# A change to a kernel

A Trainium2 kernel in Tile for eight cores. Each change is traced through the code before it is run; then its result is given, and at the end why.

## The inputs

From the reference program:

~~~python
D_MODEL = 1024
BATCH = 1
SEQ = 256
DEPTH = 2
HG_HEADS = 4
HG_DK = 128
HG_DV = 128
HG_WIDTH = HG_HEADS * HG_DV
HG_CHUNK = 64
DA_HEADS = 4
DA_HEAD_DIM = 64
DA_V_DIM = 2 * DA_HEAD_DIM
DA_WIDTH = DA_HEADS * DA_V_DIM
Q_BLOCK = 128
D_FF = 2816
N_EXPERTS = 8
TOP_K = 2
D_FF_EXPERT = 3584
N_DENSE = (DEPTH + 1) // 2
N_MOE = DEPTH // 2
ADA_CHUNKS = 6
EPS = 1e-6
IN_SIZES = (HG_HEADS * HG_DK, HG_HEADS * HG_DK, HG_WIDTH, HG_WIDTH,
            DA_HEADS * 2 * DA_HEAD_DIM, DA_HEADS * 2 * DA_HEAD_DIM, DA_WIDTH,
            D_MODEL, D_MODEL)
D_IN = sum(IN_SIZES)
kernel_name = "hybrid_hgrn2_diffattn_moe_adaln"
_drawn_inputs = setup_float32
def setup_float32(seed: int = 0) -> dict:
    key = jax.random.key(0)
    ks = jax.random.split(key, 24)
    f32 = jnp.float32
    D = D_MODEL
    def nrm(k, shape, scale):
        return jax.random.normal(k, shape, f32) * scale
    def gain(k, shape):
        return 1.0 + 0.05 * jax.random.normal(k, shape, f32)
    return {
        "x": nrm(ks[0], (BATCH, SEQ, D), 1.0),
        "c": nrm(ks[1], (BATCH, D), 1.0),
        "ada_w": nrm(ks[2], (DEPTH, D, ADA_CHUNKS * D), 0.5 * D ** -0.5),
        "ada_b": nrm(ks[3], (DEPTH, ADA_CHUNKS * D), 0.02),
        "norm_mix_g": gain(ks[4], (DEPTH, D)),
        "norm_ffn_g": gain(ks[5], (DEPTH, D)),
        "w_in": nrm(ks[6], (DEPTH, D, D_IN), D ** -0.5),
        "hgrn_lb_logits": nrm(ks[7], (DEPTH, HG_HEADS * HG_DK), 0.5),
        "hgrn_norm_g": gain(ks[8], (DEPTH, HG_DV)),
        "da_qnorm_g": gain(ks[9], (DEPTH, DA_HEAD_DIM)),
        "da_knorm_g": gain(ks[10], (DEPTH, DA_HEAD_DIM)),
        "da_lambda": nrm(ks[11], (DEPTH, 4, DA_HEAD_DIM), 0.1),
        "da_subln_g": gain(ks[12], (DEPTH, DA_V_DIM)),
        "w_branch_a": nrm(ks[13], (DEPTH, HG_WIDTH, D), HG_WIDTH ** -0.5),
        "w_branch_b": nrm(ks[14], (DEPTH, DA_WIDTH, D), DA_WIDTH ** -0.5),
        "w_out": nrm(ks[15], (DEPTH, D, D), D ** -0.5),
        "ffn_w1": nrm(ks[16], (N_DENSE, D, D_FF), D ** -0.5),
        "ffn_w3": nrm(ks[17], (N_DENSE, D, D_FF), D ** -0.5),
        "ffn_w2": nrm(ks[18], (N_DENSE, D_FF, D), D_FF ** -0.5),
        "moe_router": nrm(ks[19], (N_MOE, D, N_EXPERTS), D ** -0.5),
        "moe_w1": nrm(ks[20], (N_MOE, N_EXPERTS, D, D_FF_EXPERT), D ** -0.5),
        "moe_w3": nrm(ks[21], (N_MOE, N_EXPERTS, D, D_FF_EXPERT), D ** -0.5),
        "moe_w2": nrm(ks[22], (N_MOE, N_EXPERTS, D_FF_EXPERT, D), D_FF_EXPERT ** -0.5),
    }
def setup_float32(seed=0):
    import zlib
    import numpy as np
    out = dict(_drawn_inputs(seed))
    spreads = {}
    factors = {'hgrn_norm_g': 4.492,
     'da_qnorm_g': 5.262,
     'da_knorm_g': 4.406,
     'da_lambda': 2.669,
     'da_subln_g': 4.607}
    for name, (base, spread) in spreads.items():
        noise = np.random.default_rng([zlib.crc32(name.encode()), seed]).standard_normal(out[name].shape)
        drawn = base * np.exp(spread * noise) if base else spread * noise
        out[name] = __import__('jax').numpy.asarray(drawn.astype(out[name].dtype))
    for name, factor in factors.items():
        out[name] = (out[name] * factor).astype(out[name].dtype)
    return out
def setup_inputs():
    return {k: jnp.asarray(v).astype(jnp.bfloat16) for k, v in setup_float32(0).items()}
~~~

## The kernel

This version passes the check below. Parts that the changes do not touch are left out, as marked.

~~~python
import math
import numpy as np
import ml_dtypes
import concourse.bass as bass
from concourse import mybir
G8 = [list(range(8))]
BF = mybir.dt.bfloat16
FH = mybir.dt.float16
F32 = mybir.dt.float32
I32 = mybir.dt.int32
A = mybir.ActivationFunctionType
O = mybir.AluOpType
X = mybir.AxisListType.X
CORES = ("core_a", "core_b", "hbm")
EPS = 1e-6
NEG = -1e30
LV = [256, 128, 64, 32, 16, 8, 4, 2]
RING = 15
SET_LN = "natural_log_exp_and_others"
SET_SILU = "silu_and_others"
def input_shard_spec():
    return {
# ... lines 23 to 61 left out
def kernel(tc, ins, outs):
    nc = tc.nc
    V, S, P, T = nc.vector, nc.scalar, nc.gpsimd, nc.tensor
# ... lines 65 to 69 left out
    with tc.sbuf_pool(name="cst", bufs=1) as cst, \
# ... lines 71 to 74 left out
        def psum(dt=F32):
            return pp.tile([128, 512 if dt == F32 else 1024], dt, name="psb", tag="psb")
        warm_tile = ppw.tile([128, 512], F32, name="warm")
        keep = tc.keep_in_program_order
        def warm(n, marker=None, prev=None):
            for i in range(n):
                m = keep(T.matmul(warm_tile[:], cB[:, 0:128], cB[:, 0:512], start=True, stop=True))
                if i == 0 and prev is not None:
                    order_only(m, prev)
                if i == 0 and marker is not None:
                    after(m, marker)
        def after(inst, marker):
            if marker is not None:
                tc.add_manual_dep(inst.ins, marker.ins.name, mybir.DependencyInfo(mybir.DependencyClass.Sync, mybir.DependencyReason.DATA),
                                  reason="weight stream pacing")
        acts, pend = [], []
        def order_only(inst, prev):
            tc.add_manual_dep(inst.ins, prev.ins.name, mybir.DependencyInfo(mybir.DependencyClass.NoSync, mybir.DependencyReason.SCHED_ONLY),
                              reason="activation table order")
        def act(*a, **kw):
            inst = S.activation(*a, **kw)
            for p in pend:
                order_only(inst, p)
            acts.append(inst)
            if len(acts) > 3:
                pend.clear()
            return inst
        def table(name):
            inst = S.preload_act_table_set(name)
            for p in acts[-10:]:
                order_only(inst, p)
            acts.clear()
            pend[:] = [inst]
# ... lines 108 to 110 left out
        def done(*keys):
            consumed.update(keys)
        def ring(key):
            if key not in ring_tiles:
                order.append(key)
                ring_tiles[key] = rg.tile([128, 4096], BF, name="ring", tag="ring")
            return ring_tiles[key]
        def kp(ap):
            return ap.rearrange("(k p) c -> p k c", p=128)
        def view(key, n, c, off=0):
            return ring(key)[:, off:off + n * c].rearrange("p (k c) -> p k c", c=c)
        pieces = []
        def piece(key, off, n, c, src, parts=128):
            pieces.append((key, off, n, c, src, parts))
        def add_ada(l):
            src = kp(ins["ada_w"][l])
            for h in range(2):
                piece(f"ada{l}{h}", 0, 4, 768, src[:, 4 * h:4 * h + 4])
        def add_win(l):
            src = kp(ins["w_in"][l])
            base = (pid % 4) * 128 + (pid // 4) * 2048
            for j in (1, 0, 2, 3):
                piece(f"wA{l}", 1024 * j, 8, 128, src[:, :, bass.ds(base + 512 * j, 128)])
            for j in range(2):
                piece(f"wB{l}", 1024 * j, 8, 128, src[:, :, bass.ds(pid * 128 + 3584 + 1024 * j, 128)])
        def add_out(l):
            piece(f"wB{l}", 2048, 4, 128, kp(ins["w_branch_a"][l]))
            piece(f"wB{l}", 2560, 4, 128, kp(ins["w_branch_b"][l]))
            piece(f"wB{l}", 3072, 8, 128, ins["w_out"][l].rearrange("(p k) c -> p k c", k=8))
        def add_gu(c):
            for nm, w in (("g", "moe_w1"), ("u", "moe_w3")):
                for h in range(4):
                    piece(f"{nm}{c}", 1024 * h, 2, 512, kp(ins[w][0, 0])[:, 2 * h:2 * h + 2, 512 * c:512 * c + 512])
# ... lines 144 to 160 left out
        def stream(us, marker=None):
            while ptr[0] < len(pieces):
                key, off, k, c, src, parts = pieces[ptr[0]]
                us -= k * max(c * 2, 512) * parts / 360e3
                if us < 0 or key not in ring_tiles and len(order) >= RING and order[len(order) - RING] not in consumed:
                    return
                ptr[0] += 1
                dst = view(key, k, c, off)
                if parts < 128:
                    dst = dst[0:parts]
                after(nc.sync.dma_start(out=dst, in_=src), marker)
        table(SET_LN)
        crow = cst.tile([8, 128], BF, name="crow")
        rows = cst.tile([128, 128], BF, name="rows")
        V.memset(rows[:], 0.0)
        cB = cst.tile([128, 708], BF, name="cB")
        cP = cst.tile([128, 392], BF, name="cP")
# ... lines 178 to 180 left out
        R_AB, R_NM, R_NF, R_HG, R_SL, R_LB, R_QN, R_KN, R_LV = 8, 20, 36, 52, 54, 56, 58, 60, 62
# ... lines 182 to 186 left out
        xt = xe.tile([128, 2, 1024], BF, name="xt")
        nc.sync.dma_start(out=xt[:], in_=ins["x"][0].rearrange("(t p) d -> p t d", p=128))
        xo = xe.tile([128, 2, 128], BF, name="xo")
        nc.scalar.dma_start(out=cP[:], in_=tb_p[bass.ds(pid, 1)].rearrange("o p c -> (o p) c"))
        rows2 = cst.tile([128, 128], BF, name="rows2")
# ... lines 192 to 195 left out
        for R_, nm in ((R_QN, "da_qnorm_g"), (R_KN, "da_knorm_g")):
            nc.gpsimd.dma_start(out=rows2[R_:R_ + 2, :].rearrange("l (h d) -> l h d", h=2),
                                in_=ins[nm][:, :].unsqueeze(1).broadcast_to([2, 2, 64]))
        nc.gpsimd.dma_start(out=rows2[62:70, 0:64], in_=ins["da_lambda"].rearrange("l a d -> (l a) d"))
        rt = cst.tile([128, 8], BF, name="rt")
# ... lines 201 to 208 left out
        onest = cst.tile([128, 128], BF, name="onest")
        P.memset(onest[:], 1.0)
        ones = onest[:]
        onesf = cst.tile([128, 256], F32, name="onesf")
        P.memset(onesf[:], 1.0)
        epst = cst.tile([128, 1], F32, name="epst")
        V.memset(epst[:], EPS)
        idh = cst.tile([128, 128], FH, name="idh")
        V.tensor_copy(idh[:], ident)
        cF = cst.tile([128, 128], F32, name="cF")
        P.tensor_copy(cF[:], ident)
        vec = cst.tile([128, 128], F32, name="vec")
        ps = psum(dt=BF)
        T.transpose(ps[:, 0:8], crow[:], ident[0:8, 0:8])
        tmp = cst.tile([128, 4, 8], F32, name="cst_tmp")
        V.tensor_copy(tmp[:, 3], ps[:, 0:8])
        act(tmp[:, 0], tmp[:, 3], A.Exp, scale=-1.0)
        V.tensor_scalar(tmp[:, 1], tmp[:, 0], 1e18, 1.0, O.min, O.add)
        V.reciprocal(tmp[:, 2], tmp[:, 1])
        cs = cst.tile([128, 8], FH, name="cs")
        V.tensor_tensor(cs[:], tmp[:, 3], tmp[:, 2], O.mult)
        ps = psum(dt=BF)
        T.transpose(ps[:, 0:128], rows[:], ident)
        V.tensor_copy(vec[:, 8:52], ps[:, 8:52])
        onehot = cst.tile([128, 8], F32, name="onehot")
        agt = {}
        for n, sh, dt in (("ada0", [128, 8, 6], F32), ("ada1", [128, 8, 6], F32), ("o", [128, 8, 256], FH), ("y", [128, 8, 256], FH),
                          ("x", [128, 8, 154], F32), ("f", [128, 8, 256], BF)):
            agt[n] = wk.tile(sh, dt, name="ag_" + n)
        agv = {n: agt[n][:] for n in ("ada0", "ada1", "o", "y", "f")}
        agv["x"] = agt["x"][:, :, 0:130]
        agv["r"] = agt["x"][:]
        for t in range(2):
            agv[f"m{t}"] = agt["f"][:].rearrange("p r f -> p (r f)")[:, 1024 * t:1024 * t + 1024].rearrange("p (r c) -> p r c", r=8)
            agv[f"z{t}"] = agt["o"][:].bitcast(BF).rearrange("p r f -> p (r f)")[:, 1024 * t:1024 * t + 1024]
        nsem = 15
        with tc.collective(replica_groups=G8, shared_outs=[t[:] for t in agt.values()], sems=nsem) as cc:
            sem_i = [0]
            pace = [None]
            def gather(name, src, repeat="R p f -> S p R f", rearrange=None, sizes=None):
                sem = cc.sems[sem_i[0]]
                sem_i[0] += 1
                dst = agv[name]
                if rearrange:
                    inc = cc.remote_dma_broadcast_einops(dst, src, remote_sem=sem, rearrange=rearrange)
                else:
                    inc = cc.remote_dma_broadcast_einops(dst, src, remote_sem=sem, repeat=repeat, sizes=sizes)
                cc.wait_inc(sem, inc, acquire=[dst])
                return dst
            def ada_layer(l, hook=None):
                ps = psum()
                for h in range(2):
                    for j in range(6):
                        for k in range(4):
                            keep(T.matmul(ps[:, 6 * h + j:6 * h + j + 1], view(f"ada{l}{h}", 4, 768)[:, k, 128 * j:128 * j + 128],
                                          cs[:, 4 * h + k:4 * h + k + 1], start=k == 0, stop=k == 3))
                done(f"ada{l}0", f"ada{l}1")
                mine = wk.tile([128, 6], F32, name="ada_m", tag=f"ada_m{l}")
                adb = wk.tile([128, 6], F32, name="ada_b", tag=f"ada_b{l}")
                V.tensor_tensor(adb[:], ps[:, 0:6], vec[:, R_AB + 6 * l:R_AB + 6 * l + 6], O.add)
                pace[0] = V.tensor_tensor(mine[:], ps[:, 6:12], adb[:], O.add)
                full = gather(f"ada{l}", mine[:])
                hook and hook(cc.last_trigger)
                fv = full.rearrange("p r j -> p (r j)").rearrange("p (c k) -> p c k", k=8)
                res = cst.tile([128, 2, 8], F32, name=f"adaA{l}")
                V.scalar_tensor_tensor(res[:, 0], fv[:, 1], 1.0, vec[:, R_NM + 8 * l:R_NM + 8 * l + 8], O.add, O.mult)
                V.scalar_tensor_tensor(res[:, 1], fv[:, 4], 1.0, vec[:, R_NF + 8 * l:R_NF + 8 * l + 8], O.add, O.mult)
                shb = cst.tile([128, 2, 8], FH, name=f"shb{l}")
                V.tensor_copy(shb[:], fv[:, 0:4:3])
                own_t = cst.tile([128, 5, 8], F32, name=f"ownt{l}")
                oh = onehot[:].unsqueeze(1).broadcast_to([128, 2, 8])
                own_ops = [V.tensor_tensor(own_t[:, 0:2], res[:], oh, O.mult),
                           V.tensor_tensor(own_t[:, 2:4], fv[:, 2:6:3], oh, O.mult),
                           V.tensor_tensor(own_t[:, 4], fv[:, 3], onehot[:], O.mult)]
                own = cst.tile([128, 5], F32, name=f"own{l}")
                V.tensor_reduce(own[:], own_t[:], X, O.add)
                return dict(fv=fv, a=res, shb=shb, own=own, own_ops=own_ops)
            def start_rest(trig):
                trig = pace[0]
                order_only(V.tensor_copy(onehot[:], cP[:, 0:8]), trig)
                stream(11.8, trig)
                after(nc.sync.dma_start(out=xo[:], in_=ins["x"][0].rearrange("(t p) d -> p t d", p=128)[:, :, bass.ds(pid * 128, 128)]), trig)
                stream(10, trig)
            AD0 = ada_layer(0, start_rest)
            AD = {0: AD0}
            ps = psum(dt=BF)
            keep(T.transpose(ps[:, 0:128], rows2[:], ident))
            vec2 = V.tensor_copy(vec[:, 52:128], ps[:, 52:128])
            xsq = xe.tile([128, 2, 1024], BF, name="xsq")
            st = xe.tile([128, 4], F32, name="st")
            act(xsq[:, 0], xt[:, 0], A.Square, accum_out=st[:, 0:1])
            m = V.scalar_tensor_tensor(xsq[:, 1], xt[:, 1], 1.0, xt[:, 1], O.mult, O.mult, accum_out=st[:, 1:2])
            order_only(m, pace[0])
            order_only(vec2, m)
            act(st[:, 2:4], st[:, 0:2], A.Ln, scale=1.0 / 1024, bias=epst[:])
            act(st[:, 2:4], st[:, 2:4], A.Exp, scale=-0.5)
            xn = xe.tile([128, 2, 1024], FH, name="xn")
            for t in range(2):
                V.tensor_scalar(xn[:, t], xt[:, t], st[:, 2 + t:3 + t], None, O.mult)
            hT = xe.tile([128, 8, 256], FH, name="hT")
            warm(5)
            pts = [psum(dt=FH) for _ in range(3)]
            def hcol(k):
                b = 2 if k == 4 else k // 4
                o0 = 0 if k == 4 else 256 * (k % 4)
                return pts[b][:, o0:o0 + 256]
            for k in (0, 1, 5, 2, 6, 3, 7, 4):
                for t in range(2):
                    keep(T.transpose(hcol(k)[:, 128 * t:128 * t + 128], xn[:, t, 128 * k:128 * k + 128], idh[:]))
            warm(2)
            for k in (0, 5, 1, 6, 2, 7, 3, 4):
                pv = hcol(k)
                if k >= 5:
                    act(hT[:, k], pv, A.Identity, scale=AD0["a"][:, 0, k:k + 1], bias=AD0["fv"][:, 0, k:k + 1])
                else:
                    last = V.tensor_scalar(hT[:, k], pv, AD0["a"][:, 0, k:k + 1], AD0["fv"][:, 0, k:k + 1], O.mult, O.add)
            for m in AD0["own_ops"]:
                order_only(m, last)
            lamp = cst.tile([128, 4], F32, name="lamp")
            lams = cst.tile([128, 4], F32, name="lams")
            nlam = cst.tile([128, 2], F32, name="nlam")
            gq = cst.tile([128, 2], F32, name="gq")
            gsl = cst.tile([128, 2], F32, name="gsl")
            lb = cst.tile([128, 4], F32, name="lb")
            lnp = cst.tile([128, 1], F32, name="lnp")
            lam_init = [0.8 - 0.6 * math.exp(-0.3 * l) for l in range(2)]
            def small_vectors():
                lvv = vec[:, R_LV:R_LV + 8].rearrange("p (l b) -> p l b", b=2)
                V.tensor_tensor(lamp[:], lvv[:, :, 0], lvv[:, :, 1], O.mult)
                lampb = cst.tile([128, 2, 4], BF, name="lampb")
                V.tensor_copy(lampb[:, 0], lamp[:])
                V.tensor_tensor(lampb[:, 1], lamp[:], lampb[:, 0], O.subtract)
                ps = psum()
                for i in range(2):
                    T.matmul(ps[:, 0:4], ones, lampb[:, i], start=i == 0, stop=i == 1)
                act(lams[:], ps[:, 0:4], A.Exp)
                V.tensor_scalar(gq[:], vec[:, R_QN:R_QN + 2], 0.125, None, O.mult)
                for l in range(2):
                    V.tensor_tensor(nlam[:, l:l + 1], lams[:, 2 * l + 1:2 * l + 2], lams[:, 2 * l:2 * l + 1], O.subtract)
                    V.tensor_scalar(nlam[:, l:l + 1], nlam[:, l:l + 1], -lam_init[l], None, O.add)
                    V.tensor_scalar(gsl[:, l:l + 1], vec[:, R_SL + l:R_SL + l + 1], 1.0 - lam_init[l], None, O.mult)
                V.tensor_tensor(lb[:, 0:1], vec[:, R_LB:R_LB + 1], vec[:, R_LB + 1:R_LB + 2], O.subtract)
                act(lb[:, 1:2], lb[:, 0:1], A.Exp)
                V.tensor_scalar(lb[:, 1:2], lb[:, 1:2], 1.0, None, O.add)
                V.reciprocal(lb[:, 2:3], lb[:, 1:2])
                V.tensor_scalar(lb[:, 3:4], lb[:, 2:3], -1.0, 1.0, O.mult, O.add)
                V.tensor_scalar(lb[:, 2:3], lb[:, 2:3], 1e-30, None, O.add)
                act(lnp[:], lb[:, 3:4], A.Ln)
            xr = wk.tile([128, 256], F32, name="xr")
            def rstd_from(dst, src, n):
                act(dst, src, A.Ln, scale=1.0 / n, bias=epst[:])
                return act(dst, dst, A.Exp, scale=-0.5)
            def bcast_rstd(full, tag):
                tot = wk.tile([128, 2], F32, name="tot", tag="tot" + tag)
                V.tensor_reduce(tot[:], full[:, :, 128:130].rearrange("p r t -> p t r"), X, O.add)
                rstd_from(tot[:], tot[:], 1024)
                rep = wk.tile([128, 2, 128], FH, name="rep", tag="rep")
                V.tensor_copy(rep[:], tot[:].unsqueeze(2).broadcast_to([128, 2, 128]))
                def finish():
                    ps = psum()
                    for t in range(2):
                        keep(T.matmul(ps[:, 128 * t:128 * t + 128], rep[:, t], idh[:], start=True, stop=True))
                    R = wk.tile([128, 256], F32, name="R", tag="R")
                    if tag == "f":
                        V.tensor_copy(R[:], ps[:, 0:256])
                    else:
                        act(R[:], ps[:, 0:256], A.Copy)
                    return R
                return finish
            def send_x(a_own):
                pay = wk.tile([128, 130], F32, name="pay", tag="pay")
                V.tensor_scalar(pay[:].bitcast(FH)[:, 0:256], xr[:], a_own, None, O.mult)
                sq = wk.tile([128, 256], BF, name="sqx", tag="sqx")
                act(sq[:], xr[:], A.Square)
                ps = psum()
                for t in range(2):
                    T.matmul(ps[:, t:t + 1], sq[:, 128 * t:128 * t + 128], ones[:, 0:1], start=True, stop=True)
                warm(4)
                pace[0] = V.tensor_copy(pay[:, 128:130], ps[:, 0:2])
                return gather("x", pay[:])
            def sigmoid(dst, x, prev):
                order_only(act(dst, x, A.Exp, scale=-1.0), prev)
                V.tensor_scalar(dst, dst, 1e18, 1.0, O.min, O.add)
                act(dst, dst, A.Ln)
                act(dst, dst, A.Exp, scale=-1.0)
            def proj_bias(l, sh):
                psb = psum()
                for j in range(6):
                    w_ = view(f"wA{l}", 8, 128, 1024 * j) if j < 4 else view(f"wB{l}", 8, 128, 1024 * (j - 4))
                    for k in range(8):
                        keep(T.matmul(psb[:, j:j + 1], w_[:, k], sh[:, k:k + 1], start=k == 0, stop=k == 7))
                bias = wk.tile([128, 6], F32, name="pbias")
                V.tensor_copy(bias[:], psb[:, 0:6])
                nbias = wk.tile([128, 6], F32, name="pnbias")
                V.tensor_scalar(nbias[:], bias[:], -1.0, None, O.mult)
                return bias, nbias
            def mixer(l, hsrc, R, bias_sh):
                z = wk.tile([128, 256], F32, name="z", tag="z")
                qkv = wk.tile([128, 3, 256], FH, name="qkv", tag="qkv")
                bias = None
                def wcol(j):
                    return view(f"wA{l}", 8, 128, 1024 * j) if j < 4 else view(f"wB{l}", 8, 128, 1024 * (j - 4))
# ... lines 411 to 414 left out
                def block_g():
                    gate_mm.append(psum())
                    block_mm(3, gate_mm[0])
                def block_mm(j, ps, off=0, mid=None):
                    for i, k in enumerate((0, 1, 5, 2, 6, 3, 7, 4)):
                        if mid is not None and i == 6:
                            mid()
                        keep(T.matmul(ps[:, off:off + 256], wcol(j)[:, k], hsrc[:, k, 0:256], start=i == 0, stop=i == 7))
# ... lines 423 to 425 left out
                R = Rbox[0] if Rbox else None
# ... lines 427 to 436 left out
                for p_ in pa + [ps4]:
                    T.matmul(p_[:, 0:1], ident, ones[:, 0:1], start=True, stop=True)
                def evac(wk, a, prev=None):
                    ps, j = ((pq, 0), (pv, 2))[a]
                    if R is None:
                        m = V.tensor_copy(qkv[:, 1 + a], ps[:, 0:256])
                    else:
                        t = wk.tile([128, 256], F32, name="evqv", tag=f"evqv{a}")
# ... lines 445 to 449 left out
                    if prev is not None:
                        order_only(m, prev)
                def branch_mm(j):
                    block_mm(j, ps4, 256 * (j - 4))
                def gate(wk, prev):
                    gs = wk.tile([128, 256], F32, name="gs_h")
                    pg = gate_mm[0]
                    if R is None:
                        keep(act(gs[:], pg[:, 0:256], A.Exp, scale=-1.0))
                    else:
                        gt = wk.tile([128, 256], F32, name="gt_h")
                        order_only(V.tensor_tensor(gt[:], pg[:, 0:256], R[:], O.mult), prev)
                        keep(act(gs[:], gt[:], A.Exp, scale=-1.0, bias=nbias[:, 3:4]))
                    V.tensor_scalar(gs[:], gs[:], 1e18, 1.0, O.min, O.add)
                    yield
                    keep(act(gs[:], gs[:], A.Ln))
                    prev = yield
                    keep(act(gs[:], gs[:], A.Exp, scale=-1.0))
                    if R is None:
                        m = V.tensor_tensor(gs[:], gs[:], pg[:, 0:256], O.mult)
                    else:
                        m = V.scalar_tensor_tensor(gs[:], gt[:], bias[:, 3:4], gs[:], O.add, O.mult)
                    order_only(m, prev)
                    yield gs
                op = wk.tile([128, 256], FH, name="op", tag="op")
# ... lines 475 to 481 left out
                oall = gather("o", op[:])
                warm(4 if l == 0 else 5)
                sg = wk.tile([128, 2, 256], F32, name="sg", tag="sg")
                if R is None:
                    m = act(sg[:].rearrange("p a t -> p (a t)"), ps4[:], A.Exp, scale=-1.0)
                    yield m
                else:
                    m = V.tensor_tensor(sg[:], ps4[:].rearrange("p (a t) -> p a t", a=2), R[:].unsqueeze(1).broadcast_to([128, 2, 256]), O.mult)
                    yield m
                    for i in range(2):
                        act(sg[:, i], sg[:, i], A.Exp, scale=-1.0, bias=nbias[:, 4 + i:5 + i])
                V.tensor_scalar(sg[:], sg[:], 1e18, 1.0, O.min, O.add)
                act(sg[:], sg[:], A.Ln)
                act(sg[:], sg[:], A.Exp, scale=-1.0)
                wpa = view(f"wB{l}", 8, 128, 2048)
                wo = view(f"wB{l}", 8, 128, 3072)
# ... lines 498 to 502 left out
                for k in range(4, 8):
                    keep(T.matmul(psB[:, 0:256], wpa[:, k], oall[:, k], start=k == 4, stop=k == 7))
                warm(0 if l == 0 else 8)
                ya = wk.tile([128, 2, 256], F32, name="ya", tag="ya")
                V.tensor_tensor(ya[:, 0], psA[:, 0:256], sg[:, 0], O.mult)
                V.tensor_tensor(ya[:, 1], psB[:, 0:256], sg[:, 1], O.mult)
                yb = wk.tile([128, 256], FH, name="yb", tag="yb")
# ... lines 510 to 516 left out
                done(f"wB{l}")
                warm(2)
                V.scalar_tensor_tensor(xr[:], ps[:, 0:256], AD[l]["own"][:, 2:3], xr[:], O.mult, O.add)
                yield None
            def head_norm(wk, o, n, lhsT, gain, dst, ps, tag, prev=None):
                sq = wk.tile([128, 256], BF, name="hsq", tag="hsq" + tag)
                act(sq[:], o, A.Square)
                m = T.matmul(ps[:, 0:256], lhsT, sq[:], start=True, stop=True)
                if prev is not None:
                    order_only(m, prev)
                rs = wk.tile([128, 256], F32, name="hrs", tag="hrs" + tag)
                rstd_from(rs[:], ps[:, 0:256], n)
                V.scalar_tensor_tensor(dst, o, gain, rs[:], O.mult, O.mult)
                return ps
            def hg_body(l, zt, qkv, evac, gate, block_g, branch_mm, op, pa, wk):
# ... lines 532 to 535 left out
                a = wk.tile([128, 4, 256], F32, name="hga")
# ... lines 537 to 542 left out
                kd = wk.tile([128, 256], F32, name="hgkd")
                f = wk.tile([128, 256], F32, name="hgf")
                b2 = wk.tile([128, 2, 256], F32, name="hgb")
# ... lines 546 to 564 left out
                D = wk.tile([128, 7, 256], F32, name="hgD")
                F = wk.tile([128, 7, 256], FH, name="hgF")
                Wl = wk.tile([128, 8, 256], FH, name="hgW")
                def halves(tile, h, mid):
                    n = 128 // h
                    ps_ = tile.shape[1] * 256
                    if mid:
                        return bass.AP(tile[:].tensor, h - 1, [[ps_, 128], [2 * h, n], [256, 2], [0, h]])
                    return bass.AP(tile[:].tensor, 0, [[ps_, 128], [2 * h, n], [256 + h, 2], [1, h]])
                def lv(t, i, h):
                    return t[:, i].rearrange("p (n a b) -> p n a b", a=2, b=h)
                hs = [B // 2 for B in LV]
                for i in range(5, 7):
                    P.tensor_tensor(lv(D, i, hs[i]), halves(b2, hs[i], False), halves(b2, hs[i], True), O.subtract)
                P.tensor_tensor(Wl[:, 7], f[:], qkv[:, 1], O.mult)
                STt = wk.tile([128, 384], FH, name="hgST")
                P.memset(STt[:], 0.0)
                for grp in ((0,), (1, 2), (3, 4), (5, 6)):
                    for i in grp:
                        if i < 5:
                            V.tensor_tensor(lv(D, i, hs[i]), halves(b2, hs[i], False), halves(b2, hs[i], True), O.subtract)
                    keep(act(F[:, grp[0]:grp[-1] + 1], D[:, grp[0]:grp[-1] + 1], A.Exp))
                    for i in grp:
                        lastW = V.tensor_tensor(lv(Wl, i, hs[i]), lv(F, i, hs[i]), halves(qkv, hs[i], False), O.mult)
                vt = wk.tile([128, 2, 128], FH, name="vt_h")
# ... lines 590 to 609 left out
                for i in (5, 4, 2, 3, 0, 1):
                    for j in range(8):
# ... lines 612 to 619 left out
                        T.matmul(Gv[pr, i, j // 4], lh, rh, start=True, stop=True, tile_position=(0, 32 * (j % 4)))
                warm(4)
                Gm = wk.tile([128, 6, 2, 32], F32, name="hgG")
                V.tensor_tensor(Gm[:], Gv, maskt.unsqueeze(2).broadcast_to([128, 6, 2, 32]), O.mult)
                Gr = wk.tile([128, 2, 32], FH, name="hgGr")
                with nc.allow_low_precision(reason="the masks are disjoint: one term of each sum is not zero"):
                    V.tensor_reduce(Gr[:], Gm[:].rearrange("p l t c -> p t c l"), X, O.add)
                Sd = wk.tile([128, 2, 128], FH, name="hgSd")
                mSd = V.tensor_tensor(Sd[:].rearrange("p t (j c) -> p t j c", c=32), Gr[:].unsqueeze(2).broadcast_to([128, 2, 4, 32]),
                                cB[:, 704:708].unsqueeze(1).unsqueeze(3).broadcast_to([128, 2, 4, 32]), O.mult)
                next(gg)
                gs = gg.send(mSd)
# ... lines 632 to 636 left out
                sq = wk.tile([128, 256], BF, name="hsqh")
                keep(act(sq[:], pso[:, 0:256], A.Square))
                og = wk.tile([128, 256], F32, name="og_h")
                V.scalar_tensor_tensor(og[:], pso[:, 0:256], vec[:, R_HG + l:R_HG + l + 1], gs[:], O.mult, O.mult)
                ps = psS
                T.matmul(ps[:, 0:256], ones, sq[:], start=True, stop=True)
                rs = wk.tile([128, 256], F32, name="hrsh")
                rstd_from(rs[:], ps[:, 0:256], 128)
                warm(4)
                V.tensor_tensor(op[:], og[:], rs[:], O.mult)
            def da_body(l, zt, qkv, evac, branch_mm, op, pa, wk):
                qn = wk.tile([128, 256], FH, name="qn")
                kn = wk.tile([128, 256], FH, name="kn")
                psk = head_norm(wk, zt[:], 64, bones, vec[:, R_KN + l:R_KN + l + 1], kn[:], pa[0], "k")
                evac(wk, 0)
                psq = head_norm(wk, qkv[:, 1], 64, bones, gq[:, l:l + 1], qn[:], pa[1], "q")
# ... lines 653 to 658 left out
                vt = wk.tile([128, 2, 128], FH, name="vt_d")
                m = V.tensor_copy(vt[:], psv[:, 0:256].rearrange("p (t c) -> p t c", t=2))
                mx = wk.tile([128, 4], F32, name="mx")
                lsum = wk.tile([128, 4], F32, name="lsum")
                pe = wk.tile([128, 2, 384], F32, name="pexp")
                for c in range(2):
# ... lines 665 to 669 left out
                    for i in range(2):
                        cr = slice(128 * i, 128 + 256 * i)
                        V.tensor_reduce(mx[:, 2 * c + i:2 * c + i + 1], ps[:, cr], X, O.max, negate=True)
                        m = act(pe[:, c, cr], ps[:, cr], A.Exp, bias=mx[:, 2 * c + i:2 * c + i + 1],
                                     accum_out=lsum[:, 2 * c + i:2 * c + i + 1])
                branch_mm(5)
                warm(3)
                rl = wk.tile([128, 4], F32, name="rl")
                V.reciprocal(rl[:], lsum[:])
                V.tensor_scalar(rl[:, 2:4], rl[:, 2:4], nlam[:, l:l + 1], None, O.mult)
                w = wk.tile([128, 384], FH, name="wda")
                for i in range(2):
# ... lines 682 to 687 left out
                wT = wk.tile([128, 384], FH, name="wT")
# ... lines 689 to 692 left out
                sq = wk.tile([128, 256], BF, name="hsqo")
                act(sq[:], pso[:, 0:256], A.Square)
                ps = psq
                T.matmul(ps[:, 0:256], ones, sq[:], start=True, stop=True)
                og = wk.tile([128, 256], F32, name="og_d")
                V.tensor_scalar(og[:], pso[:, 0:256], gsl[:, l:l + 1], None, O.mult)
                rs = wk.tile([128, 256], F32, name="hrso")
                rstd_from(rs[:], ps[:, 0:256], 128)
                warm(2)
                V.tensor_tensor(op[:], og[:], rs[:], O.mult)
            mx0 = mixer(0, hT, None, None)
            stream(3.0, next(mx0))
            cw = [128, 128, 96]
            def fw(i):
                return view(("f1", "f3")[i], 8, 352)
            ps = psum(dt=BF)
            for t in range(2):
                keep(T.transpose(ps[:, 128 * t:128 * t + 128], xo[:, t], ident))
            xr_ps = ps
            warm(5)
            ytrig = next(mx0)
            stream(4.6, ytrig)
            AD[1] = AD1 = ada_layer(1)
            order_only(V.tensor_copy(xr[:], xr_ps[:, 0:256]), pace[0])
            psb = psum()
            for i in range(2):
                for j in range(3):
                    for k in range(8):
                        keep(T.matmul(psb[0:cw[j], 3 * i + j:3 * i + j + 1], fw(i)[:, k, 128 * j:128 * j + cw[j]], AD0["shb"][:, 1, k:k + 1],
                                      start=k == 0, stop=k == 7))
            warm(6)
            next(mx0)
            xes.__exit__(None, None, None)
            xa32 = send_x(AD0["own"][:, 1:2])
            stream(11.7, pace[0])
            xa = agt["x"][:].bitcast(FH)
            fb = wk.tile([128, 6], F32, name="fb")
            for j in range(3):
                after(V.tensor_copy(fb[0:cw[j], j:6:3], psb[0:cw[j], j:6:3]), pace[0])
            warm(2)
            Rf = bcast_rstd(xa32, "f")
            with tc.sbuf_pool(name="ffp", bufs=1, reuse_waits="tile") as wf:
                table(SET_SILU)
                hid = wf.tile([128, 3, 256], BF, name="hid")
                mk = None
                for j in range(3):
                    c = cw[j]
                    tt = wf.tile([128, 2, 256], F32, name="ftt", tag=f"ftt{j}")
                    for i in range(2):
                        ps = psum()
                        for k in range(8):
                            keep(T.matmul(ps[0:c, 0:256], fw(i)[:, k, 128 * j:128 * j + c], xa[:, k, 0:256], start=k == 0, stop=k == 7))
                        if i + j == 0:
                            Rf = Rf()
                        V.tensor_tensor(tt[0:c, i], ps[0:c, 0:256], Rf[0:c], O.mult)
                    act(tt[0:c, 0], tt[0:c, 0], A.Silu, bias=fb[0:c, j:j + 1])
                    V.scalar_tensor_tensor(hid[0:c, j], tt[0:c, 1], fb[0:c, 3 + j:4 + j], tt[0:c, 0], O.add, O.mult)
                table(SET_LN)
                done("f1", "f3")
                fo = wf.tile([128, 8, 256], BF, name="fo")
                f2 = view("f2", 3, 1024)
                for d in range(8):
                    ps = psum()
                    for j in range(3):
                        c = cw[j]
                        T.matmul(ps[:, 0:256], f2[0:c, j, 128 * d:128 * d + 128], hid[0:c, j], start=j == 0, stop=j == 2)
                    if d % 2:
# ... lines 760 to 764 left out
                stream(3.0, fo_last)
                pb1 = proj_bias(1, AD1["shb"][:, 0])
                warm(4)
            ps = psum()
            for r in range(8):
                keep(T.matmul(ps[:, 0:256], ident, fr[:, r], start=r == 0, stop=r == 7))
            V.scalar_tensor_tensor(xr[:], ps[:, 0:256], AD0["own"][:, 3:4], xr[:], O.mult, O.add)
            xa32 = send_x(AD1["own"][:, 0:1])
            stream(14.6, pace[0])
            mx1 = mixer(1, xa, lambda: bcast_rstd(xa32, "m"), pb1)
            stream(3.0, next(mx1))
            stream(3.0, next(mx1))
            next(mx1)
            pay = wk.tile([128, 154], F32, name="payr")
            xa2 = wk.tile([128, 256], FH, name="xa2")
            V.tensor_scalar(xa2[:], xr[:], AD1["own"][:, 1:2], None, O.mult)
            sq = wk.tile([128, 256], BF, name="sqx", tag="sqx")
            act(sq[:], xr[:], A.Square)
            shr = wk.tile([128, 128], FH, name="shr")
            V.tensor_copy(shr[:], AD1["own"][:, 4:5].broadcast_to([128, 128]))
# ... lines 785 to 789 left out
            for t in range(2):
                T.matmul(psl[:, 9 * t:9 * t + 8], xa2[:, 128 * t:128 * t + 128], rt[:], start=True, stop=True)
                T.matmul(psl[:, 9 * t + 8:9 * t + 9], sq[:, 128 * t:128 * t + 128], ones[:, 0:1], start=True, stop=True)
            warm(6)
            act(pay[:].bitcast(FH)[:, 0:256], pst[:, 0:256], A.Copy)
            m = V.tensor_copy(pay[:, 128:154], psl[:, 0:26])
            rf = gather("r", pay[:])
            stream(200, m)
            rx = rf.bitcast(FH)
            with tc.sbuf_pool(name="moe", bufs=1, reuse_waits="tile") as wm:
# ... lines 800 to 802 left out
                red = wm.tile([128, 27], F32, name="red")
                mred = V.tensor_reduce(red[:, 0:26], rf[:, :, 128:154].rearrange("p r c -> p c r"), X, O.add)
                rv = red[:, 0:18].rearrange("p (t c) -> p t c", c=9)
                rstd = wm.tile([128, 2], F32, name="mrstd")
                rstd_from(rstd[:], rv[:, :, 8], 1024)
                ow3 = wm.tile([128, 3, 8], F32, name="ow3")
                V.tensor_tensor(ow3[:], red[:].rearrange("p (a c) -> p a c", c=9)[:, :, 0:8], onehot[:].unsqueeze(1).broadcast_to([128, 3, 8]), O.mult)
                own3 = wm.tile([128, 3], F32, name="own3")
                V.tensor_reduce(own3[:], ow3[:], X, O.add)
                warm(3, mred)
                lg = wm.tile([128, 2, 8], F32, name="lg")
                for t in range(2):
                    V.scalar_tensor_tensor(lg[:, t], rv[:, t, 0:8], rstd[:, t:t + 1], red[:, 18:26], O.mult, O.add)
                m8 = wm.tile([128, 2, 8], F32, name="m8")
                for t in range(2):
                    V.max(m8[:, t], lg[:, t])
                rr = wm.tile([128, 2, 4], F32, name="rr")
                for t in range(2):
                    V.scalar_tensor_tensor(rr[:, t, 0:1], own3[:, t:t + 1], rstd[:, t:t + 1], own3[:, 2:3], O.mult, O.add)
                msk = wm.tile([128, 2], BF, name="msk")
# ... lines 823 to 825 left out
                T.matmul(psp[:, 1:2], triu, msk[:, 1:2], start=True, stop=False)
                T.matmul(psp[:, 1:2], ones, msk[:, 0:1], start=False, stop=True)
                T.matmul(psp[:, 2:3], ones, msk[:, 0:1], start=True, stop=False)
                T.matmul(psp[:, 2:3], ones, msk[:, 1:2], start=False, stop=True)
                warm(2)
                pm = wm.tile([128, 4], F32, name="pm")
                V.scalar_tensor_tensor(pm[:, 0:2], psp[:, 0:2], 1.0, msk[:], O.add, O.mult)
                V.tensor_scalar(pm[:, 2:4], pm[:, 0:2], -128.0, None, O.add)
                cnt = wm.tile([128, 2], I32, name="cnt")
                V.tensor_scalar(cnt[:, 1:2], psp[:, 2:3], 16.0, 128.0, O.max, O.min)
                V.tensor_copy(cnt[:, 0:1], psp[:, 2:3])
                Psel = wm.tile([128, 2, 128], FH, name="Psel")
                for t in range(2):
                    V.tensor_scalar(Psel[:, t], iota1, pm[:, t:t + 1], rstd[:, t:t + 1], O.is_equal, O.mult)
                V.tensor_tensor(rr[:, :, 0], rr[:, :, 0], m8[:, :, 0], O.subtract)
                V.tensor_tensor(rr[:, :, 2], m8[:, :, 1], m8[:, :, 0], O.subtract)
                act(rr[:, :, 0:3:2], rr[:, :, 0:3:2], A.Exp)
                V.tensor_scalar(rr[:, :, 2], rr[:, :, 2], 1.0, None, O.add)
                V.reciprocal(rr[:, :, 2], rr[:, :, 2])
                V.tensor_tensor(rr[:, :, 3], rr[:, :, 0], rr[:, :, 2], O.mult)
                table(SET_SILU)
                yov = wm.tile([128, 2, 1024], BF, name="yov")
                after(P.memset(yov[:], 0.0), mred)
                mzero = wm.tile([128, 512], BF, name="mzero")
                P.memset(mzero[:], 0.0)
                hE = wm.tile([128, 8, 128], BF, name="hE")
                def select(dst, P_, banks=None):
                    for h in range(2):
                        ps = banks[h] if banks else psum()
                        for k in range(4):
                            for t in range(2):
                                T.matmul(ps[:, 128 * k:128 * k + 128], rx[:, 4 * h + k, 128 * t:128 * t + 128], P_[:, t], start=t == 0, stop=t == 1)
                        V.tensor_tensor(dst[:, 4 * h:4 * h + 4], ps[:].rearrange("p (k c) -> p k c", k=4),
                                        AD1["fv"][:, 3, 4 * h:4 * h + 4].unsqueeze(2).broadcast_to([128, 4, 128]), O.add)
                select(hE, Psel)
                ncol = nc.tensor.value_load(cnt[0:1, 1:2], min_val=16, max_val=128)
                cols = nc.tensor.shape_register(0)
                setn = keep(nc.tensor.move_shape([cols], [[(1, ncol)]]))
                def ptrans(off, bank=None):
                    Pc = wm.tile([128, 2, 128], BF, name="Pc", tag="Pc")
                    for t in range(2):
                        V.tensor_scalar(Pc[:, t], iota1, pm[:, off + t:off + t + 1], rr[:, t, 3:4], O.is_equal, O.mult)
                    psc = bank[:].bitcast(BF) if bank else psum(dt=BF)
                    for t in range(2):
                        T.transpose(psc[:, 128 * t:128 * t + 128], Pc[:, t], ident)
                    PT = wm.tile([128, 256], BF, name="PT", tag=f"PT{off}")
                    V.tensor_copy(PT[:], psc[:, 0:256])
                    return PT
                PT = ptrans(0)
                hm = wm.tile([128, 28, 128], BF, name="hm")
                for c in range(7):
                    wgu = (view(f"g{c}", 8, 512), view(f"u{c}", 8, 512))
                    for h in range(2):
# ... lines 879 to 886 left out
                        sl = wm.tile([128, 256], F32, name="msl", tag=f"msl{h}")
# ... lines 888 to 904 left out
                yT = wm.tile([128, 8, 128], BF, name="yT")
                g2c = AD1["fv"][:, 5]
                psy = psum(dt=BF)
                ysl = wm.tile([128, 1024], BF, name="ysl")
                ym = wm.tile([128, 2, 1024], BF, name="ym")
# ... lines 910 to 940 left out
                zb = wm.tile([128, 2, 128], BF, name="zb")
# ... lines 942 to 952 left out
def overflow(tc, nc, ins, wm, banks, pm, rstd, rr, iota1, select, ptrans, yov, g2c, cF):
    V, S, T = nc.vector, nc.scalar, nc.tensor
    with tc.sbuf_pool(name="ovf", bufs=1, reuse_waits="tile") as wo:
        P2 = wo.tile([128, 2, 128], FH, name="P2")
        for t in range(2):
            V.tensor_scalar(P2[:, t], iota1, pm[:, 2 + t:3 + t], rstd[:, t:t + 1], O.is_equal, O.mult)
        h2 = wo.tile([128, 8, 128], FH, name="h2")
# ... lines 960 to 962 left out
        zero = wo.tile([128, 512], BF, name="ozero")
# ... lines 964 to 966 left out
        with tc.For_i(0, 3584, 128) as f:
            wx = wo.tile([128, 2, 8, 128], BF, name="owx")
            for i, nm in enumerate(("moe_w1", "moe_w3")):
                nc.sync.dma_start(out=wx[:, i], in_=ins[nm][0, 0].rearrange("(k p) c -> p k c", p=128)[:, :, bass.ds(f, 128)])
            wd = wo.tile([128, 1024], BF, name="owd")
# ... lines 972 to 975 left out
            sl = wo.tile([128, 128], F32, name="osl")
            S.activation(sl[:], ps[:, 0:128], A.Silu)
            hx = wo.tile([128, 128], BF, name="ohx")
# ... lines 979 to 983 left out
        ys = wo.tile([128, 1024], BF, name="oys")
        g2r = wo.tile([128, 8, 128], F32, name="og2r")
        V.tensor_copy(g2r[:], g2c.unsqueeze(2).broadcast_to([128, 8, 128]))
        for n in range(2):
# ... lines 988 to 990 left out
            g2s = wo.tile([128, 512], F32, name="og2s", tag=f"og2s{n}")
# ... lines 992 to 998 left out
~~~

## The check

Each version is built for the chip and then run in the instruction-level simulator with its race detector on. The run must end, and the outputs must be finite and agree with the reference within bounds. A version can fail by a data race, a semaphore race, a deadlock, NaN or inf, wrong values, a read of memory that it has not written, or a refusal by the build. The simulator fills memory that was never written with NaN and refuses most reads of bytes that still belong to an earlier tile. Tile gives a tile its slot at its first write; tiles of one tag take their slots in the order in which the code first writes them, while other ready work may be reordered; a deadlock over slots is found when the kernel is built.

## Change 1, to the kernel above

~~~diff
--- before.py
+++ after.py
@@ -300,13 +300,30 @@
             m = V.scalar_tensor_tensor(xsq[:, 1], xt[:, 1], 1.0, xt[:, 1], O.mult, O.mult, accum_out=st[:, 1:2])
             order_only(m, pace[0])
             order_only(vec2, m)
+            lamp = cst.tile([128, 4], F32, name="lamp")
+            lams = cst.tile([128, 4], F32, name="lams")
+            nlam = cst.tile([128, 2], F32, name="nlam")
+            lvv = vec[:, R_LV:R_LV + 8].rearrange("p (l b) -> p l b", b=2)
+            V.tensor_tensor(lamp[:], lvv[:, :, 0], lvv[:, :, 1], O.mult)
+            lampb = cst.tile([128, 2, 4], BF, name="lampb")
+            V.tensor_copy(lampb[:, 0], lamp[:])
+            lam_last = V.tensor_tensor(lampb[:, 1], lamp[:], lampb[:, 0], O.subtract)
             act(st[:, 2:4], st[:, 0:2], A.Ln, scale=1.0 / 1024, bias=epst[:])
             act(st[:, 2:4], st[:, 2:4], A.Exp, scale=-0.5)
             xn = xe.tile([128, 2, 1024], FH, name="xn")
             for t in range(2):
-                V.tensor_scalar(xn[:, t], xt[:, t], st[:, 2 + t:3 + t], None, O.mult)
+                m = V.tensor_scalar(xn[:, t], xt[:, t], st[:, 2 + t:3 + t], None, O.mult)
+                order_only(m, lam_last)
             hT = xe.tile([128, 8, 256], FH, name="hT")
-            warm(5)
+            lam_init = [0.8 - 0.6 * math.exp(-0.3 * l) for l in range(2)]
+            warm(4)
+            ps = psum()
+            for i in range(2):
+                keep(T.matmul(ps[:, 0:4], ones, lampb[:, i], start=i == 0, stop=i == 1))
+            act(lams[:], ps[:, 0:4], A.Exp)
+            for l in range(2):
+                V.tensor_tensor(nlam[:, l:l + 1], lams[:, 2 * l + 1:2 * l + 2], lams[:, 2 * l:2 * l + 1], O.subtract)
+                V.tensor_scalar(nlam[:, l:l + 1], nlam[:, l:l + 1], -lam_init[l], None, O.add)
             pts = [psum(dt=FH) for _ in range(3)]
             def hcol(k):
                 b = 2 if k == 4 else k // 4
@@ -324,28 +341,13 @@
                     last = V.tensor_scalar(hT[:, k], pv, AD0["a"][:, 0, k:k + 1], AD0["fv"][:, 0, k:k + 1], O.mult, O.add)
             for m in AD0["own_ops"]:
                 order_only(m, last)
-            lamp = cst.tile([128, 4], F32, name="lamp")
-            lams = cst.tile([128, 4], F32, name="lams")
-            nlam = cst.tile([128, 2], F32, name="nlam")
             gq = cst.tile([128, 2], F32, name="gq")
             gsl = cst.tile([128, 2], F32, name="gsl")
             lb = cst.tile([128, 4], F32, name="lb")
             lnp = cst.tile([128, 1], F32, name="lnp")
-            lam_init = [0.8 - 0.6 * math.exp(-0.3 * l) for l in range(2)]
             def small_vectors():
-                lvv = vec[:, R_LV:R_LV + 8].rearrange("p (l b) -> p l b", b=2)
-                V.tensor_tensor(lamp[:], lvv[:, :, 0], lvv[:, :, 1], O.mult)
-                lampb = cst.tile([128, 2, 4], BF, name="lampb")
-                V.tensor_copy(lampb[:, 0], lamp[:])
-                V.tensor_tensor(lampb[:, 1], lamp[:], lampb[:, 0], O.subtract)
-                ps = psum()
-                for i in range(2):
-                    T.matmul(ps[:, 0:4], ones, lampb[:, i], start=i == 0, stop=i == 1)
-                act(lams[:], ps[:, 0:4], A.Exp)
                 V.tensor_scalar(gq[:], vec[:, R_QN:R_QN + 2], 0.125, None, O.mult)
                 for l in range(2):
-                    V.tensor_tensor(nlam[:, l:l + 1], lams[:, 2 * l + 1:2 * l + 2], lams[:, 2 * l:2 * l + 1], O.subtract)
-                    V.tensor_scalar(nlam[:, l:l + 1], nlam[:, l:l + 1], -lam_init[l], None, O.add)
                     V.tensor_scalar(gsl[:, l:l + 1], vec[:, R_SL + l:R_SL + l + 1], 1.0 - lam_init[l], None, O.mult)
                 V.tensor_tensor(lb[:, 0:1], vec[:, R_LB:R_LB + 1], vec[:, R_LB + 1:R_LB + 2], O.subtract)
                 act(lb[:, 1:2], lb[:, 0:1], A.Exp)
@@ -360,7 +362,7 @@
                 return act(dst, dst, A.Exp, scale=-0.5)
             def bcast_rstd(full, tag):
                 tot = wk.tile([128, 2], F32, name="tot", tag="tot" + tag)
-                V.tensor_reduce(tot[:], full[:, :, 128:130].rearrange("p r t -> p t r"), X, O.add)
+                V.tensor_reduce(tot[:], full[:, :, 0:2].rearrange("p r t -> p t r"), X, O.add)
                 rstd_from(tot[:], tot[:], 1024)
                 rep = wk.tile([128, 2, 128], FH, name="rep", tag="rep")
                 V.tensor_copy(rep[:], tot[:].unsqueeze(2).broadcast_to([128, 2, 128]))
@@ -377,14 +379,14 @@
                 return finish
             def send_x(a_own):
                 pay = wk.tile([128, 130], F32, name="pay", tag="pay")
-                V.tensor_scalar(pay[:].bitcast(FH)[:, 0:256], xr[:], a_own, None, O.mult)
+                V.tensor_scalar(pay[:].bitcast(FH)[:, 4:260], xr[:], a_own, None, O.mult)
                 sq = wk.tile([128, 256], BF, name="sqx", tag="sqx")
                 act(sq[:], xr[:], A.Square)
                 ps = psum()
                 for t in range(2):
                     T.matmul(ps[:, t:t + 1], sq[:, 128 * t:128 * t + 128], ones[:, 0:1], start=True, stop=True)
                 warm(4)
-                pace[0] = V.tensor_copy(pay[:, 128:130], ps[:, 0:2])
+                pace[0] = V.tensor_copy(pay[:, 0:2], ps[:, 0:2])
                 return gather("x", pay[:])
             def sigmoid(dst, x, prev):
                 order_only(act(dst, x, A.Exp, scale=-1.0), prev)
@@ -709,30 +711,23 @@
             for t in range(2):
                 keep(T.transpose(ps[:, 128 * t:128 * t + 128], xo[:, t], ident))
             xr_ps = ps
+            V.tensor_copy(agt["x"][:].bitcast(FH)[:, :, 260:261], AD0["shb"][:, 1].unsqueeze(2))
             warm(5)
             ytrig = next(mx0)
             stream(4.6, ytrig)
             AD[1] = AD1 = ada_layer(1)
             order_only(V.tensor_copy(xr[:], xr_ps[:, 0:256]), pace[0])
-            psb = psum()
-            for i in range(2):
-                for j in range(3):
-                    for k in range(8):
-                        keep(T.matmul(psb[0:cw[j], 3 * i + j:3 * i + j + 1], fw(i)[:, k, 128 * j:128 * j + cw[j]], AD0["shb"][:, 1, k:k + 1],
-                                      start=k == 0, stop=k == 7))
-            warm(6)
+            warm(4)
             next(mx0)
             xes.__exit__(None, None, None)
             xa32 = send_x(AD0["own"][:, 1:2])
             stream(11.7, pace[0])
-            xa = agt["x"][:].bitcast(FH)
-            fb = wk.tile([128, 6], F32, name="fb")
-            for j in range(3):
-                after(V.tensor_copy(fb[0:cw[j], j:6:3], psb[0:cw[j], j:6:3]), pace[0])
+            xa = agt["x"][:].bitcast(FH)[:, :, 4:261]
             warm(2)
             Rf = bcast_rstd(xa32, "f")
             with tc.sbuf_pool(name="ffp", bufs=1, reuse_waits="tile") as wf:
                 table(SET_SILU)
+                fb = wf.tile([128, 6], F32, name="fb")
                 hid = wf.tile([128, 3, 256], BF, name="hid")
                 mk = None
                 for j in range(3):
@@ -741,7 +736,8 @@
                     for i in range(2):
                         ps = psum()
                         for k in range(8):
-                            keep(T.matmul(ps[0:c, 0:256], fw(i)[:, k, 128 * j:128 * j + c], xa[:, k, 0:256], start=k == 0, stop=k == 7))
+                            keep(T.matmul(ps[0:c, 0:257], fw(i)[:, k, 128 * j:128 * j + c], xa[:, k, 0:257], start=k == 0, stop=k == 7))
+                        V.tensor_copy(fb[0:c, 3 * i + j:3 * i + j + 1], ps[0:c, 256:257])
                         if i + j == 0:
                             Rf = Rf()
                         V.tensor_tensor(tt[0:c, i], ps[0:c, 0:256], Rf[0:c], O.mult)
~~~

### Trace

1. The hunks in order.
 - Hunk 1: `lamp`, `lams`, `nlam`, `lampb` (pool `cst`) and their ops move from `small_vectors` to before the `hT` transposes. `xn` gains an order edge on `lam_last`, `warm(5)` becomes `warm(4)`, and one `psb` tile is taken there.
 - Hunk 2: the same lines leave `small_vectors`, and `lam_init` moves up.
 - Hunk 3: `bcast_rstd` reads `full[:, :, 0:2]` instead of `128:130`.
 - Hunk 4: `send_x` puts the data at fp16 4:260 and the sums at fp32 0:2.
 - Hunk 5: a VectorE copy writes fp16 column 260 of `agt["x"]`. The early bias matmuls and their `psb` tile go, `xa` becomes columns 4:261, and `fb` moves to pool `ffp`.
 - Hunk 6: the FFN matmuls run over 257 columns, and `fb` is copied from PSUM column 256.

2. Are the inputs of the moved lambda ops written? `lvv` is `vec[:, 62:70]`. `vec2 = V.tensor_copy(vec[:, 52:128], ps[:, 52:128])` stands earlier in the code and covers columns 62 to 69. Its source is the transpose of `rows2`, whose rows 62:70 come from the `da_lambda` DMA. `lamp` therefore has a true read-after-write on `vec2`, which Tile tracks. The names `lamp`, `lams`, `nlam`, `lampb`, `lam_init` are all bound before use, and each tile is created once.

3. Do the order edges form a cycle? They are: `m` (second square) after `pace[0]`; `vec2` after `m`; `lamp`, `lampb`, `lam_last` after `vec2`; both `xn` ops after `lam_last` and after `st`. `st` needs the two squares, the `Ln` and the `Exp`, and none of those needs `xn` or the lambda ops. The TensorE chain is `transpose(rows2)`, `warm(4)`, two lambda matmuls, eight pairs of transposes. The lambda matmuls need `lampb`, which needs only the earlier `rows2` transpose; the later transposes need `xn`. The edge from `vec2` to `m` points back in the code, but `m` needs nothing from `vec2`, so no cycle appears. The loop rebinding `m` leaves the earlier edges intact, and the next use of `m` is the `own_ops` loop, which binds it anew.

4. Could the extra `psb` tile before `pts` block a slot? Its writers are the two matmuls for i = 0 and 1; its one reader is `act(lams[:], ps[:, 0:4], A.Exp)`. That act waits on the matmuls and the activation queue before it, and nothing there waits for `pts`: the `hT` acts follow it in the code. The slot count of `pp` is not printed. The first `ps` (`rows2`) is released by `vec2`, upstream of the lambda matmuls. Then `ps`, `pts` 0, 1, 2 can be live together, at most four; the lambda tile frees itself without needing another slot. The same four tiles, lambda included, are no longer taken inside `small_vectors`, and the long-held `psb` of the FFN bias disappears, so later pressure falls.

5. Lambda arithmetic: `start=i == 0, stop=i == 1` over the high and low halves of `lampb`, `ones` as bf16 stationary and `[128, 4]` output. `nlam[:, l]` is `lams[2l+1] - lams[2l] - lam_init[l]`, as before. `small_vectors` still uses `lam_init` for `gsl`, and `lam_init` is bound ahead of its call. `Exp` is in `SET_LN`, the table loaded at the top, and the skipped position in the activation list brings no switch.

6. The new payload. `pay` has 130 fp32, which is 260 fp16 columns. Writers: fp32 0:2 (fp16 0:4) from `pay[:, 0:2]`, and fp16 4:260 from `tensor_scalar`. 4 + 256 = 260, so every byte is written once, with no overlap, before `gather("x", pay[:])`. The start of the fp16 part is byte 8, element aligned.

7. The receiver. `agv["x"]` is `[:, :, 0:130]`, so each rank's block receives bytes 0 to 519 of a 616-byte row. `full[:, :, 0:2]` is the pair of sums; after `p r t -> p t r` the reduction over the 8 ranks gives `tot[128, 2]`. Fp16 columns 4:260 are the data, and `xa` starting at 4 makes `xa[:, k, 0:256]` the same 256 tokens. Are there users with the old offset? `mixer` printed reads `hsrc[:, k, 0:256]`, through the same `xa`; some lines of `mixer` are left out. The router exchange builds its own 154-column `pay`, with data at 0:256 and sums at 128:154, and reads `rf` and `rx`, not `xa`. It is self-consistent.

8. The new local write: `V.tensor_copy(agt["x"][:].bitcast(FH)[:, :, 260:261], AD0["shb"][:, 1].unsqueeze(2))`. Shapes are `[128, 8, 1]` on both sides. The bytes are 520 and 521 in each 616-byte row. Can a peer's first `x` broadcast meet it? Those writes end at byte 519, so the bytes are disjoint whichever comes first. No peer rewrites bytes 520 and up until the `r` gather, which covers 0:154. A peer reaches `r` after receiving this core's second `x` payload. That payload needs `xr`, which needs the FFN sums, which need every core's FFN matmuls. So this core's read of column 260 and its earlier copy lie behind completed data dependencies and cross-core waits. The copy is also ahead of the matmuls through a tracked read-after-write.

9. Is the tile itself ready to take a local write then? `agt["x"]` is a `wk` tile listed in `shared_outs` at the collective's entry, well before this line, and it does not belong to `xe`, whose exit frees other memory. Later ownership by another tile is excluded. The gather's `acquire=[dst]` names only 0:130, so the claimed range does not cover the extra column.

10. The 257-column matmul. Is the shape legal? Moving operand 257 ≤ 512 fp16 columns, output `ps[0:c, 0:257]` is 1028 bytes, inside one 2 KiB bank as the Trainium skill's PSUM page requires. For k = 0, 3 and 7 the moving slice is fp16 4 to 260 of row k, always inside the 308-column row. Column 256 accumulates the eight products of the weights with `shb[:, 1, k]`, the very operand and k order of the removed loop. The k index of `shb` matches row r of `agt["x"]`.

11. Does the bias escape scaling by R? `V.tensor_copy(fb[0:c, 3 * i + j:...], ps[0:c, 256:257])` takes it raw, and only `ps[0:c, 0:256]` is multiplied by `Rf`. Trips: (j=0,i=0) writes `fb[0:128, 0]`, (1,1) writes `fb[0:128, 4]`, (2,1) writes `fb[0:96, 5]`. Readers: `fb[0:c, j:j+1]` in Silu and `fb[0:c, 3+j:4+j]` in the last op, after both i trips with the same `c`. No unwritten partition is read. The VectorE read is of one fp32 PSUM operand, which is allowed.

12. `Rf = Rf()` still runs at i + j = 0 after the first group: its own `psum`, its matmuls and copy depend on `rep`, not on `fb`. The first `ps` is held meanwhile, as its multiply waits for `Rf`; that wait is met from another slot, and the `fb` copy adds a reader, not a slot need.

13. Waits that left with the removed block: `after(..., pace[0])` on `fb`, and the early reads of `f1` and `f3`. The early block read those weights after `stream(4.6, ytrig)`; now the first `fw` is later, after `stream(11.7, pace[0])`, so at least as many pieces are issued. `done("f1", "f3")` still follows the last FFN read. `psb` has no remaining reader outside `proj_bias`, which makes its own. `fb` in `wf` adds a few bytes per partition.

14. Weighing: no fault was found. The riskiest new access is the local write of column 260 in a shared receive buffer. It is closed by `agv["x"] = agt["x"][:, :, 0:130]`, which keeps the `x` broadcasts below it, and by the data path to `r`. What remains is the left-out part of `mixer` and the slot count of `pp`. The forecast is a pass.

Verdict before the run: it passes the check (chance of passing: 86 in 100).

### Result

The version passed the check.

## Why change 1 passed

A near version produced NaN or inf:

~~~text
concourse.bass_interp.WorkerFailure: Worker process crashed during simulation: 2 (exit code 1), 3 (exit code 1), 4 (exit code 1), 5 (exit code 1), 6 (exit code 1), 8 (exit code 1)
Worker 2 raised bass_rust.NonfiniteError: ag_x_179 has 5 nan elements, 0.01496647509578544%
(The other workers' errors are in this exception's `raised`, and on stderr.)
~~~

From that version to this one:

~~~diff
--- before.py
+++ after.py
@@ -363,5 +363,5 @@
             def bcast_rstd(full, tag):
                 tot = wk.tile([128, 2], F32, name="tot", tag="tot" + tag)
-                V.tensor_reduce(tot[:], full[:, :, 128:130].rearrange("p r t -> p t r"), X, O.add)
+                V.tensor_reduce(tot[:], full[:, :, 0:2].rearrange("p r t -> p t r"), X, O.add)
                 rstd_from(tot[:], tot[:], 1024)
                 rep = wk.tile([128, 2, 128], FH, name="rep", tag="rep")
@@ -380,5 +380,5 @@
             def send_x(a_own):
                 pay = wk.tile([128, 130], F32, name="pay", tag="pay")
-                V.tensor_scalar(pay[:].bitcast(FH)[:, 0:256], xr[:], a_own, None, O.mult)
+                V.tensor_scalar(pay[:].bitcast(FH)[:, 4:260], xr[:], a_own, None, O.mult)
                 sq = wk.tile([128, 256], BF, name="sqx", tag="sqx")
                 act(sq[:], xr[:], A.Square)
@@ -387,5 +387,5 @@
                     T.matmul(ps[:, t:t + 1], sq[:, 128 * t:128 * t + 128], ones[:, 0:1], start=True, stop=True)
                 warm(4)
-                pace[0] = V.tensor_copy(pay[:, 128:130], ps[:, 0:2])
+                pace[0] = V.tensor_copy(pay[:, 0:2], ps[:, 0:2])
                 return gather("x", pay[:])
             def sigmoid(dst, x, prev):
@@ -723,5 +723,5 @@
             xa32 = send_x(AD0["own"][:, 1:2])
             stream(11.7, pace[0])
-            xa = agt["x"][:].bitcast(FH)
+            xa = agt["x"][:].bitcast(FH)[:, :, 4:261]
             warm(2)
             Rf = bcast_rstd(xa32, "f")
@@ -737,6 +737,6 @@
                         ps = psum()
                         for k in range(8):
-                            keep(T.matmul(ps[0:c, 0:261], fw(i)[:, k, 128 * j:128 * j + c], xa[:, k, 0:261], start=k == 0, stop=k == 7))
-                        V.tensor_copy(fb[0:c, 3 * i + j:3 * i + j + 1], ps[0:c, 260:261])
+                            keep(T.matmul(ps[0:c, 0:257], fw(i)[:, k, 128 * j:128 * j + c], xa[:, k, 0:257], start=k == 0, stop=k == 7))
+                        V.tensor_copy(fb[0:c, 3 * i + j:3 * i + j + 1], ps[0:c, 256:257])
                         if i + j == 0:
                             Rf = Rf()
~~~

The change could most easily have broken in the FFN matmul, which now reads the received activations and one local bias column as a single run: `xa[:, k, 0:257]`. That is right only if the 256 data columns and the bias column are adjacent. `send_x` puts the sums at fp32 0:2 (fp16 0:4) and the data at fp16 4:260, the bias copy fills `[:, :, 260:261]`, and `xa = agt["x"][:].bitcast(FH)[:, :, 4:261]` takes exactly these 257 columns.

The near version kept the data at 0:256 and the fp32 sums at 128:130, which are fp16 256:260, between data and bias. Its matmul streamed `xa[:, k, 0:261]`, so four columns were the halves of two fp32 sums read as fp16. An fp32 bit pattern can decode as an fp16 NaN. The run stopped with `ag_x_179 has 5 nan elements, 0.01496647509578544%`. That share makes 33,408 elements, exactly 128 × 261, one 261-column row per partition. The message names the buffer and not the instruction, but the operand of that matmul is the only printed read of this buffer with that size.

The deciding rule comes from the code and the message: the simulator rejects non-finite values in a matmul's moving operand even when the resulting PSUM columns are never used. Now no matmul operand covers the sums.

On a chip. No chip run of this version is shown, and a pass in the simulator leaves that open.

The trace in hindsight. The forecast was right. Steps 6, 7, 8 and 10 decided it: 4 + 256 = 260 fp16 columns, receive bytes 0 to 519, bias at bytes 520 and 521, and a read of fp16 4 to 260 in a 308-column row. These recount correctly.

Step 4 is false in "The same four tiles, lambda included, are no longer taken inside `small_vectors`": only one `psum()` left `small_vectors`; the other three are `pts`, which were never there. Step 1 is inexact in the same way: only `lampb` and the lambda ops stood inside `small_vectors`, while the tiles `lamp`, `lams` and `nlam` were created just before it.

Step 10 shows the read lies in the row but does not say why the sums had to move out of the span, which is the risk the near version met.

Step 4 left the slot count of `pp` open and step 7 the unseen part of `mixer`; the pass settles both for this build and run.

To carry over. When a matmul's moving operand is widened to carry an extra column, check that every column it spans decodes to a finite value in the operand's dtype, including columns whose products are discarded; fp32 words viewed as fp16 can be NaN.
